# Deeper prefetch of gathered token rows in the expert loop, and a new order for the first loads on the SP and ACT queues

A Trainium2 kernel in raw Bass, reviewed for correctness before it was run.

## The reference

~~~python
import math
import jax, jax.numpy as jnp
from jax import lax
import numpy as np
D_MODEL = 1024
BATCH = 1
SEQ = 256
DEPTH = 2
GRID_W = 64
CTX_LEN = 256
N_MIXERS = 2
POOL_WINDOWS = (2, 4, 8, 16)
POOL_GROUP = D_MODEL // len(POOL_WINDOWS)
DN_HEADS = 8
DN_DK = D_MODEL // DN_HEADS
DN_DV = D_MODEL // DN_HEADS
DN_CONV = 5
DN_CHUNK = 64
DN_HK = DN_HEADS * DN_DK
DN_HV = DN_HEADS * DN_DV
DN_PROJ = 2 * DN_HK + 2 * DN_HV + 4 * DN_HEADS
N_GROUPS = 4
EXPERTS_PER_GROUP = 4
N_EXPERTS = N_GROUPS * EXPERTS_PER_GROUP
TOP_K = 2
D_EXPERT = D_MODEL // 4
DEEPNORM_ALPHA = (2.0 * DEPTH) ** 0.25
DEEPNORM_BETA = (8.0 * DEPTH) ** -0.25
LN_EPS = 1e-5
N_POOL_LAYERS = (DEPTH + 1) // 2
N_DN_LAYERS = DEPTH // 2
kernel_name = "hybrid_pool_deltanet_moe_prefix_dit"
def layer_norm(x, g, b):
    xf = x.astype(jnp.float32)
    mu = jnp.mean(xf, -1, keepdims=True)
    var = jnp.mean(jnp.square(xf - mu), -1, keepdims=True)
    return ((xf - mu) * lax.rsqrt(var + LN_EPS) * g.astype(jnp.float32) + b.astype(jnp.float32)).astype(x.dtype)
def modulation(cvec, w_mod, b_mod):
    m = jax.nn.silu(cvec) @ w_mod + b_mod
    return jnp.split(m, 6, axis=-1)
def modulate(x, shift, scale):
    return x * (1 + scale) + shift
def post_norm(x, y, gate, g, b):
    return layer_norm(DEEPNORM_ALPHA * x + gate * y, g, b)
def box_mean(x, k, axis):
    n = x.shape[axis]
    cs = jnp.cumsum(x.astype(jnp.float32), axis=axis)
    zero = jnp.zeros_like(lax.slice_in_dim(cs, 0, 1, axis=axis))
    cs = jnp.concatenate([zero, cs], axis=axis)
    t = jnp.arange(n)
    lo = jnp.clip(t - k // 2, 0, n)
    hi = jnp.clip(t + k - k // 2, 0, n)
    s = jnp.take(cs, hi, axis=axis) - jnp.take(cs, lo, axis=axis)
    shape = [1] * x.ndim
    shape[axis] = n
    cnt = (hi - lo).astype(jnp.float32).reshape(shape)
    return (s / cnt).astype(x.dtype)
def pool_mixer(h, w_pool, scale, rows):
    B, L, D = h.shape
    outs = []
    for gi, k in enumerate(POOL_WINDOWS):
        hg = h[..., gi * POOL_GROUP:(gi + 1) * POOL_GROUP]
        if rows is None:
            m = box_mean(hg, k, 1)
        else:
            hg2 = hg.reshape(B, rows, GRID_W, POOL_GROUP)
            m = box_mean(box_mean(hg2, k, 1), k, 2).reshape(B, L, POOL_GROUP)
        outs.append(m - hg)
    p = jnp.stack(outs, axis=2)
    y = jnp.einsum('blgc,gcd->blgd', p, w_pool).reshape(B, L, D)
    return y * scale
def short_conv(u, w):
    K, C = w.shape
    pad = K // 2
    out = lax.conv_general_dilated(u, w.astype(u.dtype)[:, None, :], window_strides=(1,),
                                   padding=[(pad, K - 1 - pad)],
                                   dimension_numbers=('NWC', 'WIO', 'NWC'),
                                   feature_group_count=C)
    return jax.nn.silu(out)
def l2norm(t):
    return t * lax.rsqrt(jnp.sum(t * t, -1, keepdims=True) + 1e-6)
def gdn_chunked(q, k, v, g, beta, s0):
    B, H, L, dk = q.shape
    dv = v.shape[-1]
    C = DN_CHUNK
    N = L // C
    q = q.reshape(B, H, N, C, dk)
    k = k.reshape(B, H, N, C, dk)
    v = v.reshape(B, H, N, C, dv)
    g = jnp.cumsum(g.reshape(B, H, N, C), -1)
    beta = beta.reshape(B, H, N, C)
    tril = jnp.tril(jnp.ones((C, C), bool))
    strict = jnp.tril(jnp.ones((C, C), bool), -1)
    decay = jnp.exp(jnp.where(tril, g[..., :, None] - g[..., None, :], -jnp.inf))
    kb = k * beta[..., None]
    A = jnp.where(strict, jnp.einsum('bhnid,bhnjd->bhnij', kb, k) * decay, 0.0)
    eye = jnp.eye(C, dtype=A.dtype)
    rhs = jnp.concatenate([v * beta[..., None], kb * jnp.exp(g)[..., None]], -1)
    sol = lax.linalg.triangular_solve(eye + A, rhs, left_side=True, lower=True, unit_diagonal=True)
    u, w = sol[..., :dv], sol[..., dv:]
    qk = jnp.einsum('bhnid,bhnjd->bhnij', q, k) * decay
    q_dec = q * jnp.exp(g)[..., None]
    k_dec = k * jnp.exp(g[..., -1:] - g)[..., None]
    g_last = jnp.exp(g[..., -1])
    def step(S, xs):
        u_n, w_n, qk_n, qd_n, kd_n, gl_n = xs
        v_new = u_n - jnp.einsum('bhcd,bhde->bhce', w_n, S)
        o = jnp.einsum('bhcd,bhde->bhce', qd_n, S) + jnp.einsum('bhij,bhje->bhie', qk_n, v_new)
        S = S * gl_n[..., None, None] + jnp.einsum('bhcd,bhce->bhde', kd_n, v_new)
        return S, o
    xs = tuple(jnp.moveaxis(t, 2, 0) for t in (u, w, qk, q_dec, k_dec, g_last))
    S, o = lax.scan(step, s0, xs)
    o = jnp.moveaxis(o, 0, 2).reshape(B, H, L, dv)
    return o, S
def gdn_mixer(h, w_in, conv_w, a_log, dt_bias, norm_g, w_out, init_f, init_b):
    B, L, _ = h.shape
    f32 = jnp.float32
    proj = h @ w_in
    qkv = short_conv(proj[..., :2 * DN_HK + DN_HV], conv_w)
    z = proj[..., 2 * DN_HK + DN_HV:2 * DN_HK + 2 * DN_HV]
    o0 = 2 * DN_HK + 2 * DN_HV
    a = proj[..., o0:o0 + 2 * DN_HEADS].reshape(B, L, 2, DN_HEADS).astype(f32)
    b = proj[..., o0 + 2 * DN_HEADS:].reshape(B, L, 2, DN_HEADS).astype(f32)
    def heads(t, d):
        return t.reshape(B, L, DN_HEADS, d).transpose(0, 2, 1, 3).astype(f32)
    q = l2norm(heads(qkv[..., :DN_HK], DN_DK)) * (DN_DK ** -0.5)
    k = l2norm(heads(qkv[..., DN_HK:2 * DN_HK], DN_DK))
    v = heads(qkv[..., 2 * DN_HK:], DN_DV)
    g = -jnp.exp(a_log.astype(f32)) * jax.nn.softplus(a + dt_bias.astype(f32))
    g = g.transpose(2, 0, 3, 1)
    beta = jax.nn.sigmoid(b).transpose(2, 0, 3, 1)
    o_f, s_f = gdn_chunked(q, k, v, g[0], beta[0], init_f)
    rev = lambda t: jnp.flip(t, axis=2)
    o_b, s_b = gdn_chunked(rev(q), rev(k), rev(v), rev(g[1]), rev(beta[1]), init_b)
    o = o_f + rev(o_b)
    o = o * lax.rsqrt(jnp.mean(o * o, -1, keepdims=True) + 1e-6) * norm_g.astype(f32)
    o = o * jax.nn.silu(heads(z, DN_DV))
    o = o.transpose(0, 2, 1, 3).reshape(B, L, DN_HV).astype(h.dtype)
    return o @ w_out, s_f, s_b
def moe(h, w_router, b_router, w_gate, w_up, w_down):
    scores = jax.nn.sigmoid((h @ w_router).astype(jnp.float32))
    sel = scores + b_router.astype(jnp.float32)
    grp = sel.reshape(*sel.shape[:-1], N_GROUPS, EXPERTS_PER_GROUP)
    grp_score = jnp.sum(lax.top_k(grp, TOP_K)[0], -1)
    g_idx = jnp.argmax(grp_score, -1)
    in_group = jnp.take_along_axis(grp, g_idx[..., None, None], axis=-2)[..., 0, :]
    _, local = lax.top_k(in_group, TOP_K)
    e_idx = g_idx[..., None] * EXPERTS_PER_GROUP + local
    wts = jnp.take_along_axis(scores, e_idx, -1)
    wts = wts / jnp.sum(wts, -1, keepdims=True)
    combine = jnp.sum(jax.nn.one_hot(e_idx, N_EXPERTS, dtype=jnp.float32) * wts[..., None], -2)
    hid = jax.nn.silu(jnp.einsum('bld,edf->blef', h, w_gate)) * jnp.einsum('bld,edf->blef', h, w_up)
    y = jnp.einsum('blef,efd->bld', hid * combine[..., None].astype(hid.dtype), w_down)
    return y.astype(h.dtype)
def setup_inputs(seed: int = 0) -> dict:
    key = jax.random.key(seed)
    ks = jax.random.split(key, 20)
    D, E, F = D_MODEL, N_EXPERTS, D_EXPERT
    nrm = jax.random.normal
    x = nrm(ks[0], (BATCH, SEQ, D), jnp.float32)
    c = nrm(ks[1], (BATCH, D), jnp.float32)
    ctx = nrm(ks[2], (BATCH, CTX_LEN, D), jnp.float32)
    c_ctx = nrm(ks[3], (D,), jnp.float32)
    w_mod = nrm(ks[4], (DEPTH, D, 6 * D), jnp.float32) * D ** -0.5
    b_mod = 0.02 * nrm(ks[5], (DEPTH, 6 * D), jnp.float32)
    ln_g = 1.0 + 0.02 * nrm(ks[6], (DEPTH, 2, D), jnp.float32)
    ln_b = 0.02 * nrm(ks[7], (DEPTH, 2, D), jnp.float32)
    pool_w = nrm(ks[8], (N_POOL_LAYERS, len(POOL_WINDOWS), POOL_GROUP, POOL_GROUP), jnp.float32) * POOL_GROUP ** -0.5 * DEEPNORM_BETA
    pool_scale = 1.0 + 0.02 * nrm(ks[9], (N_POOL_LAYERS, D), jnp.float32)
    col_scale = jnp.ones((DN_PROJ,), jnp.float32).at[2 * DN_HK:2 * DN_HK + DN_HV].set(DEEPNORM_BETA)
    dn_w_in = nrm(ks[10], (N_DN_LAYERS, D, DN_PROJ), jnp.float32) * D ** -0.5 * col_scale
    dn_conv = nrm(ks[11], (N_DN_LAYERS, DN_CONV, 2 * DN_HK + DN_HV), jnp.float32) * DN_CONV ** -0.5
    dn_a_log = jnp.log(jax.random.uniform(ks[12], (N_DN_LAYERS, 2, DN_HEADS), jnp.float32, 1.0, 16.0))
    dt = jnp.exp(jax.random.uniform(ks[13], (N_DN_LAYERS, 2, DN_HEADS), jnp.float32, math.log(1e-3), math.log(1e-1)))
    dn_dt_bias = dt + jnp.log(-jnp.expm1(-dt))
    dn_norm = 1.0 + 0.02 * nrm(ks[14], (N_DN_LAYERS, DN_DV), jnp.float32)
    dn_w_out = nrm(ks[15], (N_DN_LAYERS, DN_HV, D), jnp.float32) * DN_HV ** -0.5 * DEEPNORM_BETA
    w_router = nrm(ks[16], (D, E), jnp.float32) * D ** -0.5
    b_router = 0.01 * nrm(ks[17], (E,), jnp.float32)
    kg, ku = jax.random.split(ks[18])
    w_gate = nrm(kg, (DEPTH, E, D, F), jnp.float32) * D ** -0.5
    w_up = nrm(ku, (DEPTH, E, D, F), jnp.float32) * D ** -0.5
    w_down = nrm(ks[19], (DEPTH, E, F, D), jnp.float32) * F ** -0.5 * DEEPNORM_BETA
    return {"x": x, "c": c, "ctx": ctx, "c_ctx": c_ctx, "w_mod": w_mod, "b_mod": b_mod,
            "ln_g": ln_g, "ln_b": ln_b, "pool_w": pool_w, "pool_scale": pool_scale,
            "dn_w_in": dn_w_in, "dn_conv": dn_conv, "dn_a_log": dn_a_log, "dn_dt_bias": dn_dt_bias,
            "dn_norm": dn_norm, "dn_w_out": dn_w_out, "w_router": w_router, "b_router": b_router,
            "w_gate": w_gate, "w_up": w_up, "w_down": w_down}
def reference(x, c, ctx, c_ctx, w_mod, b_mod, ln_g, ln_b, pool_w, pool_scale,
              dn_w_in, dn_conv, dn_a_log, dn_dt_bias, dn_norm, dn_w_out,
              w_router, b_router, w_gate, w_up, w_down):
    rows = x.shape[1] // GRID_W
    B = x.shape[0]
    for i in range(DEPTH):
        last = i == DEPTH - 1
        j = i // N_MIXERS
        ml = [t[:, None, :] for t in modulation(c, w_mod[i], b_mod[i])]
        mc = modulation(c_ctx, w_mod[i], b_mod[i])
        hx = modulate(x, ml[0], ml[1])
        hc = modulate(ctx, mc[0], mc[1])
        if i % N_MIXERS == 0:
            yx = pool_mixer(hx, pool_w[j], pool_scale[j], rows)
            yc = None if last else pool_mixer(hc, pool_w[j], pool_scale[j], None)
        else:
            zeros = jnp.zeros((B, DN_HEADS, DN_DK, DN_DV), jnp.float32)
            yc, s_f, s_b = gdn_mixer(hc, dn_w_in[j], dn_conv[j], dn_a_log[j], dn_dt_bias[j],
                                     dn_norm[j], dn_w_out[j], zeros, zeros)
            yx, _, _ = gdn_mixer(hx, dn_w_in[j], dn_conv[j], dn_a_log[j], dn_dt_bias[j],
                                 dn_norm[j], dn_w_out[j], s_f, s_b)
        x = post_norm(x, yx, ml[2], ln_g[i, 0], ln_b[i, 0])
        x = post_norm(x, moe(modulate(x, ml[3], ml[4]), w_router, b_router, w_gate[i], w_up[i], w_down[i]),
                      ml[5], ln_g[i, 1], ln_b[i, 1])
        if not last:
            ctx = post_norm(ctx, yc, mc[2], ln_g[i, 0], ln_b[i, 0])
            ctx = post_norm(ctx, moe(modulate(ctx, mc[3], mc[4]), w_router, b_router, w_gate[i], w_up[i], w_down[i]),
                            mc[5], ln_g[i, 1], ln_b[i, 1])
    return x
_drawn_inputs = setup_inputs
def setup_inputs(seed=0):
    import zlib
    import numpy as np
    out = dict(_drawn_inputs(seed))
    spreads = {}
    factors = {'ctx': 3.354, 'c_ctx': 2.984, 'pool_scale': 4.445, 'dn_norm': 11.103}
    for name, (base, spread) in spreads.items():
        noise = np.random.default_rng([zlib.crc32(name.encode()), seed]).standard_normal(out[name].shape)
        drawn = base * np.exp(spread * noise) if base else spread * noise
        out[name] = __import__('jax').numpy.asarray(drawn.astype(out[name].dtype))
    for name, factor in factors.items():
        out[name] = (out[name] * factor).astype(out[name].dtype)
    return out
~~~

## The kernel before

This version passed the check below.

Parts that the change does not touch are left out, as marked.

~~~python
import math
from contextlib import ExitStack
import concourse.bass as bass
from concourse import mybir
F32 = mybir.dt.float32
I32 = mybir.dt.int32
U32 = mybir.dt.uint32
ALU = mybir.AluOpType
ACT = mybir.ActivationFunctionType
AXX = mybir.AxisListType.X
P = 128
D = 1024
KD = D // P
SEQ = 256
CTX = 256
GRID_W = 64
DEPTH = 2
HALF = P // 2
MT = SEQ // HALF
XT = SEQ // P
N_GROUPS = 4
PER_GROUP = 4
N_EXPERTS = N_GROUPS * PER_GROUP
FE = D // 4
FC = FE // P
TILE = 64
TILES = 36
PAD = 8 * MT * P
EXPERT_SLOTS = 4
MAX_TILES = MT * P // TILE
WINDOWS = (2, 4, 8, 16)
NW = len(WINDOWS)
PG = D // NW
HEADS = 8
TAPS = 5
ALPHA = (2.0 * DEPTH) ** 0.25
LN_EPS = 1e-5
L2_EPS = 1e-6
BANK = 512
NCH = 6 * D // BANK
QUAD = 4
NQ = NCH // QUAD
SLOTS = 6
COL = P // QUAD
SHIFT1, SCALE1, GATE1, SHIFT2, SCALE2, GATE2 = range(6)
CONV_ROWS = TAPS * 3 * D // P
C_IDENT, C_ONES, C_UPPER, C_UPPER_IN, C_LOWER_IN, C_IOTA = 0, 3, 4, 5, 6, 7
C_NEG_F, C_NEG_B = 11, 12
C_LEVEL_F, C_LEVEL_B = 13, 20
C_SEL_MIX, C_SEL_LAT = 1, 2
C_SLOT = 27
N_CONST = 28
EARLY = 3 * P
LEVELS = 7
def declare(nc, ctx):
    class Names:
        pass
    m = Names()
    def sb(name, shape, dt=F32):
        return ctx.enter_context(nc.sbuf_tensor(name, shape, dt))
    m.const = sb("const", [P, N_CONST * P])
    m.x = sb("x_rows", [P, MT, D])
    m.h = sb("h_rows", [P, MT, D])
    m.hT = sb("h_cols", [P, KD, MT * P])
    m.mod = sb("modulation", [P, 6 * D])
    m.sums = sb("mod_sums", [P, 2, BANK])
    m.c_cols = sb("c_cols", [P, KD, COL])
    m.ln = sb("ln_vectors", [P, 2, D])
    m.ring = sb("weight_ring", [P, 6, 2048])
    m.arena = sb("arena", [P, 14336])
    m.c_rows = sb("c_rows", [2 * KD, P])
    m.c_silu = sb("c_silu", [2 * KD, P])
    m.small = sb("small", [P, 768])
    m.meta = sb("tile_counts", [P, 2 * N_EXPERTS + 1], I32)
    m.token_of = sb("token_of_slot", [TILE, TILES], U32)
    m.place_of = sb("place_of_slot", [P, TILES], U32)
    m.row_now = sb("row_now", [TILE, 2], U32)
    m.place_now = sb("place_now", [P, 2], U32)
    m.ps = ctx.enter_context(nc.psum_tensor("banks", [P, 8, BANK], F32))
    return m
def columns(m):
    class Names:
        pass
    v = Names()
    c = m.const
    v.ident = c[:, C_IDENT * P:(C_IDENT + 1) * P]
    v.spread = [c[:, i * P:(i + 1) * P] for i in (C_SEL_MIX, C_SEL_LAT)]
    v.ones = c[:, C_ONES * P:(C_ONES + 1) * P]
    v.upper = c[:, C_UPPER * P:(C_UPPER + 1) * P]
    v.upper_in = c[:, C_UPPER_IN * P:(C_UPPER_IN + 1) * P]
    v.lower_in = c[:, C_LOWER_IN * P:(C_LOWER_IN + 1) * P]
    a = m.arena
    v.pool_m = a[:, 0:4096].rearrange("p (w t n) -> p w t n", w=NW, t=MT)
    v.pool_w = a[:, 8192:10240].rearrange("p (w c n) -> p w c n", w=NW, c=PG // P)
    v.tmp = a[:, 10240:12288].rearrange("p (b n) -> p b n", b=2)
    v.pool_scale = a[:, 12288:13312]
    w = 3 * 2048
    v.rows_in = [a[0:TILE, w + u * D:w + (u + 1) * D] for u in range(2)]
    v.rows_flat = a[0:TILE, w + 2048:w + 3072]
    v.rows = v.rows_flat.rearrange("p (n k) -> p k n", k=KD)
    v.slots_T = a[:, w + 3072:w + 3584].rearrange("p (k n) -> p k n", k=KD)
    w += 3584 + 928
    v.silu = a[:, w:w + P]
# ... lines 104 to 108 left out
    v.logits_T = a[0:N_EXPERTS, r:r + 512]
    v.lo_hot = a[:, r + 512:r + 1024].rearrange("p (j n) -> p j n", n=TILE)
    v.hi_hot = a[:, 10240:10240 + 288].rearrange("p (j n) -> p j n", n=TILES)
    v.dest = a[:, 10240 + 288:10240 + 352]
# ... lines 113 to 117 left out
    v.place = a[:, r + 1552:r + 1560]
    v.place_bits = a[:, r + 1664:r + 1664 + 24 + TILES + 4].bitcast(U32)
    v.place_parts = a[:, r + 1584:r + 1600]
    v.beaten = a[:, r + 1608:r + 1800]
    v.row_id = c[:, C_SLOT * P + TILE:C_SLOT * P + TILE + 2 * MT].rearrange("p (c t) -> p c t", c=2)
    v.half_id = c[:, C_SLOT * P + TILE + 2 * MT:C_SLOT * P + TILE + 2 * MT + 1]
    s = m.small
    v.w_router = s[:, 0:128].rearrange("p (k e) -> p k e", k=KD)
# ... lines 126 to 143 left out
class Layer:
    def __init__(self, n, tiles, x_tiles):
        self.n, self.tiles, self.x_tiles = n, tiles, x_tiles
        self.tag = f"moe{n}_"
        self.h_base = n * MT
        self.turn_base = 2 * n * MT
def build(nc, in_x, in_c, in_ctx, in_c_ctx, in_w_mod, in_b_mod,
# ... lines 151 to 154 left out
    with ExitStack() as ctx:
# ... lines 156 to 158 left out
        def s(name):
            if name not in sems:
                sems[name] = ctx.enter_context(nc.semaphore(name))
# ... lines 162 to 164 left out
        LN_BASE = {"ln0a_": 0, "ln0b_": MT, "ln1a_": 2 * MT, "ln1b_": 2 * MT + XT}
        H_BASE = {"ln0a_": 0, "ln1a_": MT}
# ... lines 167 to 207 left out
        def pe_mod_spread(pe, q, which):
            pe.wait_ge(s("mod_summed"), q + 1)
            for j in range(QUAD):
                n = QUAD * q + j
                if n >= 2:
                    pe.wait_ge(s("mod_ready"), n - 1)
                rows = slice(j * COL, j * COL + 2)
                pe.matmul(m.ps[:, 1 + j % 2, :], v.spread[which][rows, :], m.sums[rows, q % 2, :], start=True, stop=True
                          ).then_inc(s("mod_spread"), 1)
        def dve_mod(dve, q):
            dve.wait_ge(s("mod_mm"), KD * (q + 1))
            dve.wait_ge(s(f"mod_b{q % 2}"), 16 * QUAD * (q // 2 + 1))
            dve.tensor_tensor(m.sums[:, q % 2, :], m.ps[:, 0, :], m.sums[:, q % 2, :], ALU.add).then_inc(s("mod_summed"), 1)
        def act_mod(act, q):
            for j in range(QUAD):
                n = QUAD * (q % NQ) + j
# ... lines 224 to 285 left out
        def sp_expert(sp, L, e, slot):
            n = L.n * N_EXPERTS + e
            for a, w in ((0, w_gate_flat), (1, w_up_flat)):
                sp.dma_start(gate_up_flat[slot][:, a, :], w[bass.ds(n * D, D), :].rearrange("(p k) f -> p (k f)", p=P)
                             ).then_inc(s(f"expert_w{slot}"), 16)
            sp.dma_start(expert_down[slot], w_down_flat[bass.ds(n * FE, FE), :].rearrange("(c p) n -> p c n", p=P)
                         ).then_inc(s(f"expert_w{slot}"), 16)
        def expert_count(eng, e):
            nt = eng.value_load(m.meta[0:1, bass.ds(e, 1)], min_val=1, max_val=MAX_TILES)
            tb = eng.value_load(m.meta[0:1, bass.ds(e + N_EXPERTS, 1)], min_val=0, max_val=32)
            return nt, tb
        def tile_total(eng):
# ... lines 298 to 301 left out
        def sp_moe(sp, L):
            sp.wait_ge(s("h_stored"), 16 * (L.h_base + L.tiles))
            sp.wait_ge(s("router_mm"), 5 * L.n + 1)
            sp_expert(sp, L, 3, 3)
# ... lines 306 to 312 left out
        def pe_router(pe, L, beside=lambda: None):
            t_ = L.tag
            for n in range(2 * L.tiles):
                t, half = divmod(n, 2)
                if half == 0:
                    pe.wait_ge(s("ln_h"), L.h_base + t + 1)
                if n >= 2:
                    pe.wait_ge(s("router_hT"), L.turn_base + n - 1)
# ... lines 321 to 323 left out
                mm.then_inc(s("router_turned"), 1)
            pe.wait_ge(s("router_hT"), L.turn_base + 2 * L.tiles)
            pe.wait_ge(s("small_loads"), 32)
            for k in range(KD):
                mm = pe.matmul(m.ps[0:N_EXPERTS, 4, 0:L.tiles * P], v.w_router[:, k, :],
                               m.hT[:, k, 0:L.tiles * P], start=(k == 0), stop=(k == KD - 1))
            mm.then_inc(s("router_mm"), 1)
            pe.wait_ge(s("router_logits_T"), L.n + 1)
            for t in range(L.tiles):
                mm = pe.transpose(m.ps[:, 5, t * N_EXPERTS:(t + 1) * N_EXPERTS], v.logits_T[:, t * P:(t + 1) * P],
                                  v.ident[0:N_EXPERTS, 0:N_EXPERTS])
            mm.then_inc(s("router_mm"), 1)
            beside()
            T, E = L.tiles, N_EXPERTS
# ... lines 338 to 352 left out
            for j in range(2 * T):
                for h in range(2):
                    mm = pe.matmul(m.ps[h * TILE:(h + 1) * TILE, 5, 0:TILES], v.lo_hot[:, j, :], v.hi_hot[:, j, :],
                                   start=(j == 0), stop=(j == 2 * T - 1))
            mm.then_inc(s("router_mm"), 1)
        def act_router(act, L):
            t_ = L.tag
            for n in range(2 * L.tiles):
                t, half = divmod(n, 2)
                act.wait_ge(s("router_turned"), L.turn_base + n + 1)
                act.copy(m.hT[:, 4 * half:4 * half + 4, t * P:(t + 1) * P],
                         m.ps[:, 6 + n % 2, :].rearrange("p (k n) -> p k n", k=4)).then_inc(s("router_hT"), 1)
            act.wait_ge(s("router_mm"), 5 * L.n + 1)
            act.copy(v.logits_T[:, 0:L.tiles * P], m.ps[0:N_EXPERTS, 4, 0:L.tiles * P]).then_inc(s("router_logits_T"), 1)
            act.wait_ge(s("router_mm"), 5 * L.n + 2)
            act.activation(v.scores[:, 0:L.tiles * N_EXPERTS], m.ps[:, 5, 0:L.tiles * N_EXPERTS],
                           ACT.Sigmoid).then_inc(s("router_scores"), 1)
        route_steps = [0]
        def dve_router(dve, L):
            t_ = L.tag
            T, E, G, Q = L.tiles, N_EXPERTS, N_GROUPS, PER_GROUP
# ... lines 374 to 387 left out
            pairs = v.pairs[:, 0:T * G * 6].rearrange("p (a q) -> p a q", q=6)
            at = 0
            for d in range(1, Q):
                n = did(dve.tensor_tensor(pairs[:, :, at:at + Q - d], by_group[:, :, 0:Q - d], by_group[:, :, d:Q], ALU.add))
                at += Q - d
            gsum = v.group_sum[:, 0:T * G]
            gsum3 = gsum.rearrange("p (t g) -> p t g", t=T)
# ... lines 395 to 427 left out
            dve.wait_ge(s("router_mm"), 5 * L.n + 3)
            need(did(dve.tensor_scalar(v.over, v.const_iota[0:E, TILE - 1:8 * TILE:TILE], m.ps[0:E, 5, T * E:T * E + 1], None,
                                       ALU.is_lt)))
            need(did(dve.tensor_reduce(v.expert_tiles, v.over, AXX, ALU.add)))
# ... lines 432 to 439 left out
            need(did(dve.tensor_copy(m.meta[:, :], m.ps[:, 4, T * E:T * E + 2 * E + 1])))
            need(did(dve.tensor_scalar(odd, total, 1, None, ALU.bitwise_and)))
            did(dve.tensor_tensor(total, total, odd, ALU.add))
            need(did(dve.tensor_tensor(m.meta[:, E - 1:E], m.meta[:, E - 1:E], odd, ALU.add)))
# ... lines 444 to 447 left out
            need(did(dve.scalar_tensor_tensor(
                out=dest3, in0=m.ps[:, 4, T * E + E:T * E + 2 * E].unsqueeze(1).to_broadcast([P, T, E]), scalar=float(TILE),
                in1=dest3, op0=ALU.mult, op1=ALU.add)))
            need(did(dve.tensor_tensor(dest, dest, hot, ALU.mult)))
# ... lines 452 to 458 left out
            did(dve.tensor_scalar(hi, slot_of, 6, None, ALU.logical_shift_right))
            need(did(dve.tensor_scalar(lo, slot_of, TILE - 1, None, ALU.bitwise_and)))
            hi_f, lo_f = v.place_parts[:, 0:2 * T], v.place_parts[:, 8:8 + 2 * T]
            did(dve.tensor_copy(hi_f, hi))
            need(did(dve.tensor_copy(lo_f, lo)))
            lo_hot, hi_hot = v.lo_hot[:, 0:2 * T, :], v.hi_hot[:, 0:2 * T, :]
            n = did(dve.scalar_tensor_tensor(
                out=hi_hot, in0=v.const_iota[:, 0:TILES].unsqueeze(1).to_broadcast([P, 2 * T, TILES]), scalar=-1.0,
                in1=hi_f.unsqueeze(2).to_broadcast([P, 2 * T, TILES]), op0=ALU.add, op1=ALU.is_equal))
            did(dve.scalar_tensor_tensor(
                out=lo_hot, in0=v.const_iota[:, 0:TILE].unsqueeze(1).to_broadcast([P, 2 * T, TILE]), scalar=-1.0,
                in1=lo_f.unsqueeze(2).to_broadcast([P, 2 * T, TILE]), op0=ALU.add, op1=ALU.is_equal))
            need(n)
            for c in range(2):
                ids = hi_hot[:, c * T:(c + 1) * T, :]
                n = did(dve.tensor_tensor(ids, ids, v.row_id[:, c, 0:T].unsqueeze(2).to_broadcast([P, T, TILES]), ALU.mult))
            need(n)
            dve.sem_inc(s("router_places"), 1)
            for c in range(2):
                masked = v.masked[:, 0:T * E].rearrange("p (t e) -> p t e", t=T)
                need(did(dve.tensor_tensor(masked, dest3, place[:, c * T:(c + 1) * T].unsqueeze(2).to_broadcast([P, T, E]),
                                           ALU.is_equal)))
                need(did(dve.tensor_tensor(masked, masked, comb3, ALU.mult)))
                ins = dve.tensor_reduce(v.weights[:, c, 0:T], masked, AXX, ALU.add)
                if c == 0:
                    need(did(ins))
                    dve.wait_ge(s("router_mm"), 5 * L.n + 5)
                    table = v.place_bits[0:TILE, 24:24 + TILES]
                    need(did(dve.tensor_scalar(table, m.ps[0:TILE, 5, 0:TILES], float(PAD), None, ALU.add)))
                    dve.tensor_scalar(m.row_now[:, :], table[:, 0:2], MT * P - 1, None, ALU.bitwise_and
                                      ).then_inc(s("router_table"), 1)
                    dve.tensor_scalar(m.token_of[:, :], table, MT * P - 1, None, ALU.bitwise_and).then_inc(s("router_table"), 1)
                    dve.tensor_scalar(m.place_of[:, :], m.ps[:, 5, 0:TILES], 2.0, v.half_id, ALU.mult, ALU.add
                                      ).then_inc(s("router_table"), 1)
                else:
                    ins.then_inc(s("router_weights"), 1)
        h_dram = nc.dram_tensor("h_of_tokens", (MT * P, D), F32).ap()
        y_dram = nc.dram_tensor("y_of_tokens", (2 * MT * P, D), F32).ap()
        y_halves = y_dram.rearrange("r (h n) -> (r h) n", h=2)
        B_GU, B_HID, B_TURN, B_DOWN = 0, 2, 6, 7
        def pe_moe(pe, L):
            t_ = L.tag
            def turn(k0, k1):
                for k in range(k0, k1):
                    mm = pe.transpose(m.ps[:, B_TURN, k * TILE:(k + 1) * TILE], v.rows[:, k, :], v.ident[0:TILE, 0:TILE])
                return mm
            def column_half(bank, h):
                return m.ps[h * TILE:(h + 1) * TILE, bank, :]
            pe.wait_ge(s(t_ + "rows_copied"), 1)
            turn(0, KD).then_inc(s("turned_first"), 1)
            pe.wait_ge(s("router_meta"), L.n + 1)
            nt, tb = expert_count(pe, 0)
            for e in range(N_EXPERTS):
                slot = e % EXPERT_SLOTS
                w_gu, w_d = expert_gate_up[slot], expert_down[slot]
                with pe.Fori(0, nt) as i:
                    q = tb + i
                    pe.wait_ge(s(f"expert_w{slot}"), 48 * (e // EXPERT_SLOTS) + 48 * (EXPERT_SLOTS * L.n + 1))
                    pe.wait_ge(s(t_ + "slots_T"), q + 1)
                    pe.wait_ge(s(t_ + "rows_copied"), q + 2)
                    for k in range(KD):
                        for h in range(2):
# ... lines 521 to 536 left out
        def act_moe(act, L):
            t_ = L.tag
            act.activation(m.c_silu[:, :], m.c_rows[:, :], ACT.Silu)
            def copied(u):
                act.copy(v.rows_flat, v.rows_in[u]).then_inc(s(t_ + "rows_copied"), 1)
            def tile(j, u, first=False):
                q = 2 * j + u
                act.wait_ge(s(t_ + "gate_up"), q + 1)
                act.activation(v.silu, m.ps[:, B_GU, 0:P], ACT.Silu).then_inc(s(t_ + "silu"), 1)
                act.wait_ge(s(t_ + "turned"), q + 1)
                act.wait_ge(s(t_ + f"rows{u}"), 16 * j + 32)
                copied(u)
                act.wait_ge(s(t_ + "down"), q + 1)
# ... lines 550 to 557 left out
            act.wait_ge(s("router_meta"), L.n + 1)
            pairs = tile_total(act) // 2
            tile(0, 0, True)
            tile(0, 1, True)
            with act.Fori(1, pairs) as j:
                tile(j, 0)
                tile(j, 1)
        def dve_moe(dve, L):
            t_ = L.tag
            def turned():
                dve.tensor_copy(v.slots_T, m.ps[:, B_TURN, :].rearrange("p (k n) -> p k n", k=KD)).then_inc(s(t_ + "slots_T"), 1)
            dve.wait_ge(s("turned_first"), L.n + 1)
            turned()
            with dve.Fori(0, tile_total(dve)) as q:
                dve.wait_ge(s(t_ + "silu"), q + 1)
                dve.tensor_tensor(v.hid_rows, v.silu, m.ps[:, B_GU, P:2 * P], ALU.mult).then_inc(s(t_ + "hid_rows"), 1)
                dve.wait_ge(s(t_ + "hid_turned"), q + 1)
                dve.tensor_copy(v.hidden.rearrange("p f n -> p (f n)"), m.ps[:, B_HID, 0:P]).then_inc(s(t_ + "hidden"), 1)
                dve.wait_ge(s(t_ + "turned"), q + 1)
                turned()
        def pool_moe(pool, L):
            t_ = L.tag
            for t in range(L.tiles):
                pool.wait_ge(s("ln_h"), L.h_base + t + 1)
                pool.dma_start(h_dram[t * P:(t + 1) * P, :], m.h[:, t, :]).then_inc(s("h_stored"), 16)
            pool.wait_ge(s("router_table"), 3 * L.n + 3)
            def rows(u):
                pool.indirect_dma_start(v.rows_in[u], None, h_dram, bass.IndirectOffsetOnAxis(m.row_now[:, u:u + 1], 0)
                                        ).then_inc(s(t_ + f"rows{u}"), 16)
            pool.wait_ge(s("h_stored"), 16 * (L.h_base + L.tiles))
            rows(0)
            rows(1)
            pool.wait_ge(s("router_meta"), L.n + 1)
            pairs = tile_total(pool) // 2
            last_row = pool.to_reg(4 * MT * P - 1)
            def pair(j, first=False):
                for u in range(2):
                    pool.wait_ge(s(t_ + "rows_copied"), 2 * j + u - 1)
                    pool.tensor_copy(m.row_now[:, u:u + 1], m.token_of[:, bass.ds(2 * j + u, 1)]).then_inc(s(t_ + f"row_now{u}"), 1)
                    pool.wait_ge(s("h_stored"), 16 * (L.h_base + L.tiles))
                    pool.wait_ge(s(t_ + f"row_now{u}"), j)
                    rows(u)
                    if not first:
                        pool.wait_ge(s(t_ + f"y_stored{u}"), 16 * j - 16)
                    pool.tensor_copy(m.place_now[:, u:u + 1], m.place_of[:, bass.ds(2 * j + u - 2, 1)]
                                     ).then_inc(s(t_ + f"place_now{u}"), 1)
                    pool.wait_ge(s("router_table"), 3 * L.n + 3)
                    pool.wait_ge(s(t_ + f"place_now{u}"), j)
                    pool.wait_ge(s(t_ + f"y_tile{u}"), j)
                    pool.indirect_dma_start(y_halves, bass.IndirectOffsetOnAxis(m.place_now[:, u:u + 1], 0), v.y_tile[u], None,
                                            bounds_check=last_row, oob_is_err=False).then_inc(s(t_ + f"y_stored{u}"), 16)
            pair(1, True)
            with pool.Fori(2, pairs + 1) as j:
                pair(j)
        def sp_back(sp, L):
            pairs = tile_total(sp) // 2
            for u in range(2):
                sp.wait_ge(s(L.tag + f"y_stored{u}"), 16 * pairs)
            for t in range(L.tiles):
                if t >= 2:
                    sp.wait_ge(s("y_weighted"), L.h_base + t - 1)
                for c in range(2):
                    row = (c * MT + t) * P
                    sp.dma_start(v.back[:, t, c, :], y_dram[row:row + P, :]).then_inc(s(f"y_back{t % 2}"), 16)
        def act_back(act, L, t):
            act.wait_ge(s("router_weights"), L.n + 1)
            act.wait_ge(s(f"y_back{t % 2}"), 32 * (2 * L.n + t // 2 + 1))
            act.activation(v.back[:, t, 0, :], v.back[:, t, 0, :], ACT.Identity, scale=v.weights[:, 0, t:t + 1]
                           ).then_inc(s("y_weighted"), 1)
        def act_moe_norms(act, L, tag):
            act_back(act, L, 0)
            for t in range(L.tiles):
                if t + 1 < L.tiles:
                    act_back(act, L, t + 1)
                act_norm(act, tag, t, L.x_tiles[t])
        def dve_back(dve, L, t):
            n = L.h_base + t + 1
            y = v.back[:, t, 0, :]
            dve.wait_ge(s("y_weighted"), n)
# ... lines 637 to 639 left out
        def pe_pool(pe, beside, between, after):
            for c in range(KD):
# ... lines 642 to 646 left out
                for t in range(MT):
                    for g in range(2):
                        rows = slice(g * HALF, (g + 1) * HALF)
                        mm = pe.matmul(m.ps[:, 3 + 2 * (c % 2) + g, 0:SEQ], m.h[rows, t, c * P:(c + 1) * P],
                                       v.pool_m[rows, c * P // PG, t, :], start=(t == 0), stop=(t == MT - 1))
                mm.then_inc(s("pooled"), 1)
                beside(c)
# ... lines 654 to 674 left out
        TT = (CTX + SEQ) // P
        CT = CTX // P
        ORDER = ((0, 1, 2, 3), (1, 0, 3, 2))
        a = m.arena
        at = [0]
        def take(n, shape=None, **kw):
            r = a[:, at[0]:at[0] + n]
            at[0] += n
            return r.rearrange(shape, **kw) if shape else r
        norm_g = take(128)
        taps = take(128)
        w_ab = take(256, "p (k n) -> p k n", k=KD)
        NV = 2 * HEADS
# ... lines 688 to 701 left out
        NBT = [take(512, "p (t n) -> p t n", t=TT) for _ in range(2)]
        QK = [take(256, "p (t n) -> p t n", t=XT) for _ in range(2)]
# ... lines 704 to 712 left out
        o_ss, o_rs = take(2), take(2)
        assert at[0] <= 13312, at[0]
        X = [take(512, "p (t n) -> p t n", t=TT) for _ in range(2)]
        assert at[0] <= 14336, at[0]
        conv_rows = k_rows.rearrange("p t n -> p (t n)")[0:CONV_ROWS, 0:P]
        abT = exp_q.rearrange("p d n -> p (d n)")[0:2 * NV, :]
# ... lines 719 to 721 left out
        gc_dram = nc.dram_tensor("decay_rows", (TT * NV, P), F32).ap()
# ... lines 723 to 725 left out
        def vec(x, t, d, h):
            return x[:, bass.ds(t * NV + d * HEADS + h, 1)]
        def vecs(x, d, h):
            return x.rearrange("p (t c) -> p t c", t=TT)[:, :, bass.ds(d * HEADS + h, 1)].to_broadcast([P, TT, P])
        def marks(keys):
            return {k: n + 1 for n, k in enumerate(keys)}
        DIRS = (0, 1)
        LAST = LEVELS - 1
        RP = marks([(k, st, d) for st in range(TT) for k in ("kS", "v", "S") for d in DIRS
                    if not (k == "kS" and st == 0) and not (k == "S" and st == TT - 1)])
        RD = marks([(k, st, d) for st in range(TT) for ks in (("r",), ("vd", "vn"), ("S",)) for d in DIRS for k in ks
# ... lines 737 to 751 left out
        def sp_head(sp, h, b):
            w = in_dn_w_in[0].rearrange("(k p) n -> p k n", p=P)
            for j, c in enumerate((1, 2, 0, 3)):
                sp.dma_start(head_w[b][:, j, :, :], w[:, :, bass.ds(c * D + h * P, P)]).then_inc(s(f"head_w{b}"), 16)
        SIDE = {"k_rows": (6, 0), "k+": (6, 1), "out-": (6, 2), "q+": (6, 3), "k_norm+": (6, 4),
                "q_norm+": (6, 5), "kk+": (6, 6), "v_rows": (7, 0), "v+": (7, 1), "z+": (7, 2), "qk+": (7, 3)}
        SIDE6, SIDE7 = 7, 4
        AHEAD6, AHEAD7 = 5, 3
        AHEAD = {"k+": 0, "v+": 0, "q+": 1, "z+": 1, "k_norm+": 2, "q_norm+": 3, "kk+": 4, "qk+": 2}
        SETUP = -1
# ... lines 762 to 778 left out
        PROJ = ("k+", "v+", "q+", "z+")
# ... lines 780 to 796 left out
        def act_project(act, h, j):
# ... lines 798 to 805 left out
            else:
                if not ahead:
                    act.wait_ge(s("z_gate"), h + 1)
                side_done(act.activation(z_silu, bank(7)[:, 0:SEQ].rearrange("p (t n) -> p t n", t=XT), ACT.Silu),
                          PROJ[j], h)
        def conv_out(j, b):
            return (kT[b], vT, qT[b])[j]
        def dve_conv(dve, h, b, j):
# ... lines 814 to 821 left out
            for c in range(TAPS):
                tap = taps[:, bass.ds(h + (c * 3 * HEADS + chunk), 1)]
                src = pad[j][:, :, c:c + SEQ]
                if c == 0:
# ... lines 826 to 830 left out
        def act_conv(act, h, b, j):
            act.wait_ge(s("conv_step"), 3 * TAPS * (h + 1) + TAPS * (j + 1))
            act.activation(conv_out(j, b), conv_out(j, b), ACT.Silu).then_inc(s("conv_silu"), 1)
        def pool_square(pool, h, b, j, first=False):
            pool.wait_ge(s("conv_silu"), 3 * (h + 1) + (1, 0, 3)[j])
# ... lines 836 to 867 left out
        def sp_along(sp, h):
            if not (isinstance(h, int) and h == SETUP):
                sp.wait_ge(s("decay_exp"), 2 * (h + 1))
                sp.wait_ge(s("exp_q"), h + 1)
            rows = gc_dram.rearrange("(t d h) n -> h d t n", t=TT, d=2)[bass.ds(h + 1, 1)]
            for d in DIRS:
                sp.dma_start(along[:, d], rows[0, d].partition_broadcast(P)).then_inc(s("along"), 16)
        def dve_decay(dve, h):
            dve.wait_ge(s("along"), 32 * (h + 1) + 32)
# ... lines 877 to 1093 left out
        def act_output(act, h, use=None):
            side_wait(act, "out-", h, use)
            side_done(act.copy(oT[:, bass.ds(h - 1, 1), :].rearrange("p a n -> p (a n)"), bank(6)[:, 0:SEQ]),
                      "out-", h)
        def pe_head(pe, h, b, first=False, last=False):
# ... lines 1099 to 1214 left out
        def pe_dn_cumulate(pe):
            pe.wait_ge(s("dn_gates"), 2)
            W = TT * NV
# ... lines 1218 to 1231 left out
        def act_dn_setup(act):
            for n in range(2 * MT):
                t, half = divmod(n, 2)
                act.wait_ge(s("dn_turned"), n + 1)
                src = m.ps[:, 6 + n % 2, :].rearrange("p (k n) -> p k n", k=4)
                for seg, c in ((CTX, 0), (0, HALF)):
                    act.copy(m.hT[:, 4 * half:4 * half + 4, seg + t * HALF:seg + (t + 1) * HALF], src[:, :, c:c + HALF]
                             ).then_inc(s("dn_hT"), 1)
            act.wait_ge(s("dn_setup_mm"), 1)
# ... lines 1241 to 1267 left out
        def dve_dn_setup(dve):
# ... lines 1269 to 1286 left out
            W = TT * NV
# ... lines 1288 to 1298 left out
            for j in range(3):
                dve_conv(dve, SETUP, 0, j)
            for j in (0, 2):
                dve_normed(dve, SETUP, 0, j)
            dve_mod(dve, NQ + 2)
            dve_decay(dve, SETUP)
            for d in DIRS:
                dve_nbt(dve, SETUP, d)
        def pe_dn_out(pe):
            pe.wait_ge(s("w_out"), 32)
            pe.wait_ge(s("side6_read"), SIDE6 * (HEADS - 1) + AHEAD6 + 3)
            for t in range(XT):
                for half in range(2):
                    for h in range(HEADS):
                        mm = pe.matmul(bank(2 * t + half), oT[:, h, t * P:(t + 1) * P],
                                       w_out[h // 4][:, h % 4, half * BANK:(half + 1) * BANK],
                                       start=(h == 0), stop=(h == HEADS - 1))
                mm.then_inc(s("dn_y"), 1)
        def dn_y(t):
            return m.ps[:, 2 * t:2 * t + 2, :].rearrange("p a n -> p (a n)")
        def ln_loads(act, layer, sub):
            act.dma_start(m.ln[:, 0, :], in_ln_g[layer, sub].partition_broadcast(P)).then_inc(s("ln_vec"), 16)
            act.dma_start(m.ln[:, 1, :], in_ln_b[layer, sub].partition_broadcast(P)).then_inc(s("ln_vec"), 16)
        @block.sync
        def _(sp):
            sp_mod(sp, 0)
            sp.dma_start(v.pool_m, in_pool_m).then_inc(s("pool_m"), 16)
            sp.dma_start(v.pool_w, in_pool_w[0].rearrange("w (c p) d -> p w c d", p=P)).then_inc(s("pool_vectors"), 16)
            for q in range(1, NQ + 1):
                sp_mod(sp, q)
                if q == 1:
                    sp.dma_start(m.const[:, EARLY:], in_const[:, EARLY:]).then_inc(s("const_rest"), 16)
            sp.wait_ge(s("pooled"), KD)
            sp_expert(sp, L0, 2, 2)
            sp.wait_ge(s("mod_mm"), KD * (NQ + 1))
            sp_moe_first(sp, L0)
            sp_moe(sp, L0)
            sp_back(sp, L0)
            sp_mod(sp, NQ + 1)
            for b in range(2):
                sp.wait_ge(s("mod_mm"), KD * (NQ + 2) - 2 + 2 * b)
                sp_head(sp, b, b)
            sp_mod(sp, NQ + 2, 0, 2)
            sp.wait_ge(s("in1_h"), MT)
            for t in range(XT):
                sp.dma_start(m.x[HALF:P, 2 * t, :], m.x[0:HALF, 2 * t + 1, :]).then_inc(s("x_moved"), 16)
            sp.wait_ge(s("dn_setup_rows"), 4)
            sp.dma_start(gc_dram, gcT).then_inc(s("gc_rows"), 16)
            sp.wait_ge(s("gc_rows"), 16)
            sp.wait_ge(s("x_moved"), 32)
            sp_along(sp, SETUP)
            sp_mod(sp, NQ + 2, 2, KD)
            sp.wait_ge(s("mod_mm"), 2 * KD * NQ)
# ... lines 1352 to 1357 left out
                    sp.wait_ge(s("side7_mm"), SIDE7 * (2 * i + b - 3) + AHEAD7 + 3)
                    sp_head(sp, 2 * i + b, b)
                    sp_along(sp, 2 * i + b - 1)
            sp.wait_ge(s("dn_y"), XT)
            sp_moe_first(sp, L1)
            sp_expert(sp, L1, 2, 2)
            sp_moe(sp, L1)
            sp_back(sp, L1)
            for n, t in enumerate(L1.x_tiles):
                sp.wait_ge(s("ln_x"), 2 * MT + XT + n + 1)
                sp.dma_start(out_dram[0, n * P:(n + 1) * P, :], m.x[:, t, :]).then_inc(s("stored"), 16)
            sp.wait_ge(s("stored"), 16 * XT)
        @block.gpsimd
        def _(pool):
            pool_moe(pool, L0)
            pool.wait_ge(s("dn_gates"), 3)
            pool.wait_ge(s("x_moved"), 32)
            pool_square(pool, SETUP, 0, 0)
            pool_square(pool, SETUP, 0, 2)
            heads(pool, pool_head)
            pool_moe(pool, L1)
        @block.scalar
        def _(act):
            act.dma_start(m.c_rows[0:KD, :], in_c[0].rearrange("(k p) -> k p", p=P)).then_inc(s("c_loaded"), 16)
            act.dma_start(m.c_rows[KD:2 * KD, :], in_c_ctx.rearrange("(k p) -> k p", p=P)).then_inc(s("c_loaded"), 16)
            act.dma_start(m.const[:, 0:EARLY], in_const[:, 0:EARLY]).then_inc(s("const"), 16)
            act.dma_start(m.x[0:HALF, :, :], in_x[0].rearrange("(t p) d -> p t d", p=HALF)).then_inc(s("x_loaded"), 16)
            act.dma_start(m.x[HALF:P, :, :], in_ctx[0].rearrange("(t p) d -> p t d", p=HALF)).then_inc(s("x_loaded"), 16)
            act.dma_start(v.pool_scale, in_pool_scale[0].partition_broadcast(P)).then_inc(s("pool_vectors"), 16)
            ln_loads(act, 0, 0)
            act.dma_start(v.w_router, in_w_router.rearrange("(k p) e -> p k e", p=P)).then_inc(s("small_loads"), 16)
            act.dma_start(v.b_router, in_b_router.partition_broadcast(P)).then_inc(s("small_loads"), 16)
            act.wait_ge(s("c_loaded"), 32)
            act.activation(m.c_silu[:, :], m.c_rows[:, :], ACT.Silu).then_inc(s("c_silu"), 1)
            act_mod(act, 0)
            act_pool(act)
            act_mod(act, 1)
            for t in range(MT):
                act_norm(act, "ln0a_", t, t)
                if t == 2:
                    act_mod(act, 2)
            act.wait_ge(s("ln_x"), MT)
            ln_loads(act, 0, 1)
            act_router(act, L0)
            act.wait_ge(s("in0_h"), MT)
            act_mod(act, NQ)
            act_moe(act, L0)
            act_moe_norms(act, L0, "ln0b_")
            act.wait_ge(s("ln_x"), 2 * MT)
            ln_loads(act, 1, 0)
            act_dn_small(act)
            act_dn_setup(act)
            act_mod(act, NQ + 1)
            act_dn_exps(act)
            act.wait_ge(s("pads"), 3)
            act_dn_first(act)
            act.wait_ge(s("ln_gated"), 2 * MT)
            act_mod(act, NQ + 2)
            heads(act, act_head)
            for t in range(XT):
                act_norm(act, "ln1a_", t, L1.x_tiles[t])
# ... lines 1419 to 1424 left out
        def _(pe):
            pe.wait_ge(s("c_silu"), 1)
            pe.wait_ge(s("const"), 16)
            pe.transpose(m.ps[:, 7, 0:2 * KD], m.c_silu[:, :], v.ident[0:2 * KD, 0:2 * KD]).then_inc(s("c_turned"), 1)
            pe.wait_ge(s("c_spread"), 2)
            for k in range(KD):
# ... lines 1431 to 1453 left out
        def _(dve):
# ... lines 1455 to 1467 left out
            dve_mod(dve, 0)
            dve.wait_ge(s("x_loaded"), 32)
            first_h("in0_", 4)
            dve_mod(dve, 1)
# ... lines 1472 to 1509 left out
def constants():
    import numpy as np
    i, j = np.arange(P)[:, None], np.arange(P)[None, :]
    c = np.zeros((P, N_CONST * P), np.float32)
    def put(at, value):
        c[:, at * P:at * P + value.shape[1]] = value
    put(C_IDENT, i == j)
    put(C_SEL_MIX, i % COL == np.where(j < HALF, 0, 1))
    put(C_SEL_LAT, (i % COL == 0) & (j >= 0))
    put(C_ONES, np.ones((P, P)))
    put(C_UPPER, i < j)
    put(C_UPPER_IN, i <= j)
    put(C_LOWER_IN, i >= j)
    ids = C_SLOT * P + TILE
    c[:, ids:ids + 2 * MT] = i + P * np.arange(2 * MT)[None, :] - PAD
    c[:, ids + 2 * MT] = 2 * PAD + (np.arange(P) >= TILE)
    put(C_IOTA, np.tile(np.arange(1, MT * P + 1), (P, 1)))
    put(C_NEG_F, np.where(i <= j, 0.0, -1e30))
# ... lines 1528 to 1540 left out
    for w, k in enumerate(WINDOWS):
        for g, box_of in enumerate((np.kron(box(SEQ // GRID_W, k), box(GRID_W, k)), box(CTX, k))):
            pool[g * HALF:(g + 1) * HALF, w] = (box_of - np.eye(SEQ)).T.reshape(MT, HALF, SEQ).transpose(1, 0, 2)
    return c, np.ascontiguousarray(pool)
_INS = ["x", "c", "ctx", "c_ctx", "w_mod", "b_mod", "ln_g", "ln_b", "pool_w", "pool_scale", "dn_w_in", "dn_conv",
        "dn_a_log", "dn_dt_bias", "dn_norm", "dn_w_out", "w_router", "b_router", "w_gate", "w_up", "w_down"]
def kernel(**inputs):
# ... lines 1548 to 1554 left out
    for name, a in given:
        a = _np.ascontiguousarray(a)
        arrays[f"in_{name}_dram"] = a
        args.append(nc.dram_tensor(f"in_{name}_dram", a.shape, F32, kind="ExternalInput").ap())
    args.append(nc.dram_tensor("out_dram", (1, SEQ, D), F32, kind="ExternalOutput").ap())
# ... lines 1560 to 1562 left out
~~~

## The change

The token gathers of the mixture-of-experts loop should be issued further ahead, so that ScalarE finds the rows for tile q+2 already in SBUF. `row_now` grows to four columns, so that the first four gathers can leave before Pool reads the tile counts. Each later pair then stores its finished tiles first and refills the row buffers for two tiles further on. At the start of the kernel the loads of `x` and `ctx` move to the SP queue, and ScalarE reaches the SiLU of the conditioning vector and the first modulation block before it issues its less urgent loads.

~~~diff
--- before.py
+++ after.py
@@ -73,9 +73,9 @@
     m.small = sb("small", [P, 768])
     m.meta = sb("tile_counts", [P, 2 * N_EXPERTS + 1], I32)
     m.token_of = sb("token_of_slot", [TILE, TILES], U32)
     m.place_of = sb("place_of_slot", [P, TILES], U32)
-    m.row_now = sb("row_now", [TILE, 2], U32)
+    m.row_now = sb("row_now", [TILE, 4], U32)
     m.place_now = sb("place_now", [P, 2], U32)
     m.ps = ctx.enter_context(nc.psum_tensor("banks", [P, 8, BANK], F32))
     return m
 def columns(m):
@@ -484,9 +484,9 @@
                     need(did(ins))
                     dve.wait_ge(s("router_mm"), 5 * L.n + 5)
                     table = v.place_bits[0:TILE, 24:24 + TILES]
                     need(did(dve.tensor_scalar(table, m.ps[0:TILE, 5, 0:TILES], float(PAD), None, ALU.add)))
-                    dve.tensor_scalar(m.row_now[:, :], table[:, 0:2], MT * P - 1, None, ALU.bitwise_and
+                    dve.tensor_scalar(m.row_now[:, :], table[:, 0:4], MT * P - 1, None, ALU.bitwise_and
                                       ).then_inc(s("router_table"), 1)
                     dve.tensor_scalar(m.token_of[:, :], table, MT * P - 1, None, ALU.bitwise_and).then_inc(s("router_table"), 1)
                     dve.tensor_scalar(m.place_of[:, :], m.ps[:, 5, 0:TILES], 2.0, v.half_id, ALU.mult, ALU.add
                                       ).then_inc(s("router_table"), 1)
@@ -580,24 +580,22 @@
             for t in range(L.tiles):
                 pool.wait_ge(s("ln_h"), L.h_base + t + 1)
                 pool.dma_start(h_dram[t * P:(t + 1) * P, :], m.h[:, t, :]).then_inc(s("h_stored"), 16)
             pool.wait_ge(s("router_table"), 3 * L.n + 3)
-            def rows(u):
-                pool.indirect_dma_start(v.rows_in[u], None, h_dram, bass.IndirectOffsetOnAxis(m.row_now[:, u:u + 1], 0)
+            def rows(u, at):
+                pool.indirect_dma_start(v.rows_in[u], None, h_dram, bass.IndirectOffsetOnAxis(m.row_now[:, at:at + 1], 0)
                                         ).then_inc(s(t_ + f"rows{u}"), 16)
             pool.wait_ge(s("h_stored"), 16 * (L.h_base + L.tiles))
-            rows(0)
-            rows(1)
+            for u in range(2):
+                rows(u, u)
+            for u in range(2):
+                pool.wait_ge(s(t_ + "rows_copied"), u + 1)
+                rows(u, 2 + u)
             pool.wait_ge(s("router_meta"), L.n + 1)
             pairs = tile_total(pool) // 2
             last_row = pool.to_reg(4 * MT * P - 1)
             def pair(j, first=False):
                 for u in range(2):
-                    pool.wait_ge(s(t_ + "rows_copied"), 2 * j + u - 1)
-                    pool.tensor_copy(m.row_now[:, u:u + 1], m.token_of[:, bass.ds(2 * j + u, 1)]).then_inc(s(t_ + f"row_now{u}"), 1)
-                    pool.wait_ge(s("h_stored"), 16 * (L.h_base + L.tiles))
-                    pool.wait_ge(s(t_ + f"row_now{u}"), j)
-                    rows(u)
                     if not first:
                         pool.wait_ge(s(t_ + f"y_stored{u}"), 16 * j - 16)
                     pool.tensor_copy(m.place_now[:, u:u + 1], m.place_of[:, bass.ds(2 * j + u - 2, 1)]
                                      ).then_inc(s(t_ + f"place_now{u}"), 1)
@@ -605,8 +603,14 @@
                     pool.wait_ge(s(t_ + f"place_now{u}"), j)
                     pool.wait_ge(s(t_ + f"y_tile{u}"), j)
                     pool.indirect_dma_start(y_halves, bass.IndirectOffsetOnAxis(m.place_now[:, u:u + 1], 0), v.y_tile[u], None,
                                             bounds_check=last_row, oob_is_err=False).then_inc(s(t_ + f"y_stored{u}"), 16)
+                    pool.wait_ge(s(t_ + "rows_copied"), 2 * j + u + 1)
+                    pool.tensor_copy(m.row_now[:, u:u + 1], m.token_of[:, bass.ds(2 * j + u + 2, 1)]
+                                     ).then_inc(s(t_ + f"row_now{u}"), 1)
+                    pool.wait_ge(s("h_stored"), 16 * (L.h_base + L.tiles))
+                    pool.wait_ge(s(t_ + f"row_now{u}"), j)
+                    rows(u, u)
             pair(1, True)
             with pool.Fori(2, pairs + 1) as j:
                 pair(j)
         def sp_back(sp, L):
@@ -1321,8 +1325,10 @@
             act.dma_start(m.ln[:, 1, :], in_ln_b[layer, sub].partition_broadcast(P)).then_inc(s("ln_vec"), 16)
         @block.sync
         def _(sp):
             sp_mod(sp, 0)
+            sp.dma_start(m.x[0:HALF, :, :], in_x[0].rearrange("(t p) d -> p t d", p=HALF)).then_inc(s("x_loaded"), 16)
+            sp.dma_start(m.x[HALF:P, :, :], in_ctx[0].rearrange("(t p) d -> p t d", p=HALF)).then_inc(s("x_loaded"), 16)
             sp.dma_start(v.pool_m, in_pool_m).then_inc(s("pool_m"), 16)
             sp.dma_start(v.pool_w, in_pool_w[0].rearrange("w (c p) d -> p w c d", p=P)).then_inc(s("pool_vectors"), 16)
             for q in range(1, NQ + 1):
                 sp_mod(sp, q)
@@ -1380,17 +1386,15 @@
         def _(act):
             act.dma_start(m.c_rows[0:KD, :], in_c[0].rearrange("(k p) -> k p", p=P)).then_inc(s("c_loaded"), 16)
             act.dma_start(m.c_rows[KD:2 * KD, :], in_c_ctx.rearrange("(k p) -> k p", p=P)).then_inc(s("c_loaded"), 16)
             act.dma_start(m.const[:, 0:EARLY], in_const[:, 0:EARLY]).then_inc(s("const"), 16)
-            act.dma_start(m.x[0:HALF, :, :], in_x[0].rearrange("(t p) d -> p t d", p=HALF)).then_inc(s("x_loaded"), 16)
-            act.dma_start(m.x[HALF:P, :, :], in_ctx[0].rearrange("(t p) d -> p t d", p=HALF)).then_inc(s("x_loaded"), 16)
+            act.wait_ge(s("c_loaded"), 32)
+            act.activation(m.c_silu[:, :], m.c_rows[:, :], ACT.Silu).then_inc(s("c_silu"), 1)
+            act_mod(act, 0)
             act.dma_start(v.pool_scale, in_pool_scale[0].partition_broadcast(P)).then_inc(s("pool_vectors"), 16)
             ln_loads(act, 0, 0)
             act.dma_start(v.w_router, in_w_router.rearrange("(k p) e -> p k e", p=P)).then_inc(s("small_loads"), 16)
             act.dma_start(v.b_router, in_b_router.partition_broadcast(P)).then_inc(s("small_loads"), 16)
-            act.wait_ge(s("c_loaded"), 32)
-            act.activation(m.c_silu[:, :], m.c_rows[:, :], ACT.Silu).then_inc(s("c_silu"), 1)
-            act_mod(act, 0)
             act_pool(act)
             act_mod(act, 1)
             for t in range(MT):
                 act_norm(act, "ln0a_", t, t)
~~~

## The check

The check is the build for the chip, then a run in the instruction-level simulator with its race detector on. The run must end, and the outputs must be finite and agree with the reference within bounds. The ways it can end:

A. it passes
B. a data race: two accesses to the same memory (SBUF, PSUM or DRAM) that nothing orders, a PSUM bank conflict among them
C. a semaphore race: a wait that different increments can meet, or an increment or clear that is not ordered with a wait and can change what the wait sees
D. deadlock or hang: instructions wait on each other for ever, whether the build finds the cycle, the simulator stops, or the run times out
E. NaN or inf turns up in an output or on the way
F. wrong values: finite, but they differ from the reference by more than the check allows
G. a read of memory that was never written or still holds another tile's data, or an access out of bounds
H. the build refuses the kernel: no space, an operand or instruction that the hardware rules do not allow, or a check of the builder such as low-precision accumulation
I. the chip stops the program with an error

## The review, before the run

**Gather against copy.** From the visible waits, `rows_copied` >= n means that tile n-1 has been copied to `rows_flat`. ACT's tile q waits for `rows{u}` at `16 * j + 32` and then copies tile q+2.
- The prologue refill waits for `rows_copied` u+1, so `rows_in[u]` is free before tile 2+u lands in it.
- In pair j the wait is `2 * j + u + 1`, so tile 2j+u has been copied before tile 2j+u+2 overwrites the buffer. This is safe.
- ACT can copy only after `rows{u}` arrived, so the earlier gather on that semaphore has finished. It no longer reads `row_now[:, u]` when Pool rewrites that column. The second prologue gather reads column 2+u, which is not rewritten inside the loop.

**Deadlock.** ACT's tile(j-1, u) needs 16j+16, which is j+1 gathers. Two prologue gathers plus those of pairs 1 to j-1 give exactly j+1. `y_tile{u}` >= j comes after that copy in ACT's order, so the `rows_copied` wait is already met. The prologue needs ACT's second copy, which `turned_first` allows before `router_meta`. No cycle was found.

**Indices.** The tile sum is at most 31, rounded up to 32, so pairs <= 16. The last read is `token_of` column 2·16+1+2 = 35, the last of `TILES` = 36. Unused slots give 4096 & 511 = 0, a valid token. The declared maximum in `tile_total` is not shown. A maximum of 34 would put a static bounds check at column 37.

**The end of the loop, which deserves the least trust.** Count the gathers per u over a whole layer.
- Before: one in the prologue plus one per pair, pairs+1 in all. ACT's last wait is 16(pairs-1)+32 = 16(pairs+1), so every gather was awaited, the unused ones included.
- After: two in the prologue plus one per pair, pairs+2 in all. ACT's loop is unchanged and still stops at 16(pairs+1).

The final `rows(u, u)` of each buffer, for tiles 2·pairs+2 and 2·pairs+3, is therefore awaited by no visible line. `sp_back` waits for `y_stored{u}`, which belongs to the scatters, and for `y_weighted`, but not for `rows{u}`. Pool moves on to `dn_gates` without a wait on `rows{u}`. The next layer uses other semaphores, `moe1_rows{u}`.

These orphan DMAs of layer 0 write `rows_in`, arena columns 6144 to 8191 on 64 partitions. The delta-net section reuses the arena through `take(...)`, contiguously from column 0 under a 14336 bound. Its buffers very probably cover those columns, and its writers have no happens-before edge from the last gather for u=1.

The same orphans read `row_now`, which DVE rewrites in layer 1, and `h_dram`, which layer 1 stores again. The Trainium skill's "DMA: Bandwidth & Descriptors" says that two DMAs on one queue are not ordered and that only the completion semaphore shows that data landed. Even granting queue order, the last gather for u=1 is followed by no DMA of that loop.

In practice the gather probably lands long before the reuse, so the values would likely be right. A race detector that works on ordering would still report the conflict.

**Start-up moves.** `x_loaded` still totals 32, and DVE waits for 32 after `dve_mod(dve, 0)`. SP issues these loads after `sp_mod(sp, 0)`, which depends on PE progress, the conditioning vector and DVE's `sums_clear`. ACT's SiLU depends on `c_loaded` alone. `act_mod(act, 0)` needs `mod_spread`, and nothing visible on that path waits for `pool_scale`, `ln_loads` or the router loads. Those loads keep their semaphores and counts.

**Other semaphores.** `row_now{u}` rises once per pair and is awaited at j. `place_now` and `y_stored` keep their guards. `router_table` still gets three increments per layer, and the wider `row_now` write falls under the first.

**Numerics and shapes.** `table[:, 0:4]` matches `[TILE, 4]`. No arithmetic changes.

Chances: A 14, B 72, C 3, D 3, E 1, F 2, G 2, H 2, I 1.

Forecast: B.

## The result

The version failed with a data race.

~~~text
RaceCondition: Single-core race (core 0)
WRITE(arena) without proper synchronization with prior op WRITE(arena) that updates moe0_rows1 to 224, but this WRITE only waited on moe0_rows1 >= 208. Both are SDMA packets (numbered per (queue, engine) ring, over the whole run, in the order their producers registered them): prior is packets on SWDGE queue 0 (qPoolDynamic) engines 0,1,2,3,4,5,6,7,8,9,10,11,12,13,14,15 (#55 on engine 0); current is packets on HWDGE queue of SP (qSPDynamicHW) engines 0,1,2,3,4,5,6,7,8,9,10,11,12,13,14,15 (#108 on engine 0): different DMA queues, and nothing but a waited semaphore orders packets across queues. R [cut]
Prior Instruction I-901 :  PL DMACopy out=[dt.float32@arena_set+7168:[[14336, 64], [1, 1024]]] in=[dt.float32@h_of_tokens_set:[[1024, 512], [1, 1024]], dt.uint32@row_now_set+1:[[4, 64], [1, 1]], R[Pool_last_index_899]] queue=qPoolDynamic mode=Copy oob_is_err=True cce_op=AluOpType.bypass single_packet=False ant_dge_precooked=False  update:S[moe0_rows1]+=16
Current Instruction I-383 :  SP DMACopy out=[dt.float32@arena_set+7168:[[14336, 128], [1, 1024]]] in=[dt.float32@y_of_tokens_set+917504:[[1024, 128], [1, 1024]]] queue=qSPDynamicHW mode=Copy oob_is_err=True cce_op=AluOpType.bypass single_packet=False ant_dge_precooked=True  update:S[y_back1]+=16
~~~

## The repair

A later version passed the same check. Against the failing version:

~~~diff
--- before.py
+++ after.py
@@ -611,18 +611,19 @@
                     pool.wait_ge(s(t_ + f"row_now{u}"), j)
                     rows(u, u)
             pair(1, True)
             with pool.Fori(2, pairs + 1) as j:
                 pair(j)
         def sp_back(sp, L):
             pairs = tile_total(sp) // 2
             for u in range(2):
                 sp.wait_ge(s(L.tag + f"y_stored{u}"), 16 * pairs)
+                sp.wait_ge(s(L.tag + f"rows{u}"), 16 * pairs + 32)
             for t in range(L.tiles):
                 if t >= 2:
                     sp.wait_ge(s("y_weighted"), L.h_base + t - 1)
                 for c in range(2):
                     row = (c * MT + t) * P
                     sp.dma_start(v.back[:, t, c, :], y_dram[row:row + P, :]).then_inc(s(f"y_back{t % 2}"), 16)
         def act_back(act, L, t):
             act.wait_ge(s("router_weights"), L.n + 1)
             act.wait_ge(s(f"y_back{t % 2}"), 32 * (2 * L.n + t // 2 + 1))
~~~

## Why

The fault is a count that no longer closes at the end of the expert loop. The change makes Pool issue one more gather per row buffer than any engine awaits.

**The numbers.** The tool gives 224 and 208 for `moe0_rows1`. Each gather adds 16, so there were 14 gathers on u=1 and 13 were awaited.
- Pool now issues two per buffer in the prologue, `rows(u, u)` and `rows(u, 2 + u)`.
- It issues one more in each `pair(j)`, for j = 1 to `pairs`. That is `pairs` + 2 = 14, so `pairs` = 12 in layer 0.
- ACT waits at `act.wait_ge(s(t_ + f"rows{u}"), 16 * j + 32)`. Its loop `act.Fori(1, pairs)` ends at j = 11, and 16·11 + 32 = 208.
- Before the change there were `pairs` + 1 gathers per buffer, 16·13 = 208. ACT's last wait covered them all.

**The two writes.** The prior write goes to `arena` column 7168 on 64 partitions. `rows_in[1]` starts at 3·2048 + 1024 = 7168. Its index operand is `row_now_set+1`, column 1, so it is a `rows(u, u)` for u=1 and not the prologue's `rows(u, 2 + u)`. The increment to 224 is the fourteenth, so it comes from `pair(12)`.

The current write is in `sp_back`. Its source offset 917504 is row 896, and (c·MT + t)·128 = 896 gives c = 1, t = 3. `y_back1` agrees with t = 3. So `v.back[:, 3, 1, :]` occupies the bytes of `rows_in[1]`.

**The order of events.** In `pair(12)` with u=1, Pool issues the last scatter and then the last gather. SP's `sp_back` waits for `y_stored{u}` >= 16·12, which the scatters raise, and then loads `v.back`. Its knowledge of `rows1` comes only through other engines and stops at ACT's 208. Nothing orders the gather that makes 224 before SP's load into the same bytes.

The message names u=1 and not u=0. The last gather for u=0 precedes the last u=1 scatter on the same Pool queue, and SP awaits that scatter's `y_stored1`. The detector may count that as ordering; the output does not say so.

**The repair.** `sp.wait_ge(s(L.tag + f"rows{u}"), 16 * pairs + 32)` makes SP wait for 16·(`pairs` + 2), which is 224 here. That is the full count of each buffer, so every gather has landed before the first `v.back` load. It is a cure: it adds the missing completion wait and hides nothing. Pool's last gathers do not wait for `sp_back`, so the wait can be met. The later version passed. The surplus gathers are still issued and their rows are never used.

The moved `x_loaded`, `pool_scale`, `ln_loads` and router loads play no part; the repair leaves them alone. The four-column `row_now` is not at fault in itself. The prologue's second pair of gathers, together with the loop's unchanged trip count, creates the surplus.

**Not settled.** The output shows one race. Whether the delta-net buffers, `row_now` or `h_dram` would have been reported next is not run. The definition of `v.back` is left out, so its full overlap is known only from the two addresses.

## On a chip

It could do harm. The Trainium skill's "DMA: Bandwidth & Descriptors" states that the ordering a kernel author has between DMAs is the awaited completion semaphore, so a late gather could overwrite partitions 0 to 63 of `v.back[:, 3, 1, :]` with rows of `h_dram` and give wrong values without an error. The t=3 loads come after `y_weighted` waits, so the gather has probably landed by then, but no chip run is shown.

## The review in hindsight

The review was right, and the deciding step was the count per buffer: "After: two in the prologue plus one per pair, pairs+2 in all. ACT's loop is unchanged and still stops at 16(pairs+1)." With `pairs` = 12 these are exactly the tool's 224 and 208. It also singled out u=1 as the buffer whose last gather "is followed by no DMA of that loop", and that is the buffer in the message.

One real flaw is the victim. The review looked for the overwriter in the delta-net section, which "reuses the arena through `take(...)`". It treated `sp_back` only as a place that fails to wait. Yet `sp_back` itself writes, at `sp.dma_start(v.back[:, t, c, :], ...)`, after its `y_stored` waits and, for t = 3, a `y_weighted` wait, and that was the conflict reported. The definition of `v.back` is left out, so its address could not be computed. Its destination was still worth naming as the nearest candidate.

For the same reason the remark that "the gather probably lands long before the reuse" rested on a reuse later than the real one. The letter does not change.

## What to carry to other kernels

When a change deepens a prefetch, count the issues and the awaited completions again over the whole loop, prologue and last trip included. A prefetch whose data nobody uses still writes its buffer, so its completion must be known before those bytes get another use, most directly by a wait on its own semaphore. A wait on the semaphore of a transfer issued earlier, here the last u=1 scatter's `y_stored1`, does not stand in for the later gather's own. Look first at the transfers issued right after the loop, before later phases.
